# A change to a kernel

A Trainium2 kernel in raw Bass. Each change is traced through the code before it is run; then its result is given, and at the end why.

## The inputs

From the reference program:

~~~python
D_MODEL = 1024
BATCH = 1
SEQ = 512
DEPTH = 1
N_META = 16
CHUNK = 64
N_PAD = CHUNK - N_META
GLA_HEADS = 4
GLA_DK = 128
GLA_DV = 256
GLA_KEY = GLA_HEADS * GLA_DK
GLA_VAL = GLA_HEADS * GLA_DV
GATE_RANK = 16
GATE_TAU = 16.0
SSM_WIDTH = D_MODEL
SSM_GROUP = 16
SSM_GROUPS = SSM_WIDTH // SSM_GROUP
SSM_STATE = 64
D_FF = 4 * D_MODEL
EPS = 1e-6
Q_END = GLA_KEY
K_END = Q_END + GLA_KEY
V_END = K_END + GLA_VAL
R_END = V_END + GLA_VAL
A_END = R_END + GATE_RANK
U_END = A_END + SSM_WIDTH
G1_END = U_END + D_MODEL
IN_WIDTH = G1_END + D_MODEL
N_HEADS = 8
QK_NOPE_DIM = 64
QK_ROPE_DIM = 32
V_HEAD_DIM = 64
Q_LORA_RANK = 384
KV_LORA_RANK = 256
ROPE_BASE = 10000.0
Q_BLOCK = 128
QK_DIM = QK_NOPE_DIM + QK_ROPE_DIM
ATTN_WIDTH = N_HEADS * V_HEAD_DIM
CONV_CHANNELS = 512
CONV_KERNEL = 31
N_GROUPS = 4
EXPERTS_PER_GROUP = 8
TOP_K_IN_GROUP = 2
D_EXPERT = 128
IN_COLS = Q_LORA_RANK + KV_LORA_RANK + QK_ROPE_DIM + 2 * CONV_CHANNELS + 2 * D_MODEL
def setup_inputs(seed=0):
    out = dict(first_inputs(seed))
    for name, value in second_inputs(seed + 1).items():
        if name != "x":
            out[name + "_2"] = value
    return out
def setup_inputs(seed=0):
    import zlib
    import numpy as np
    out = dict(_drawn_inputs(seed))
    spreads = {}
    factors = {'a_re': 8.0,
     'b_re': 3.301,
     'b_im': 3.365,
     'c_re': 3.314,
     'c_im': 3.359,
     'b_glu': 4.515,
     'ada_b_2': 5.447,
     'norm1_g_2': 8.0,
     'norm2_g_2': 8.0,
     'q_norm_g_2': 8.0,
     'w_uq_2': 4.716,
     'kv_norm_g_2': 8.0,
     'conv_b_2': 8.0,
     'conv_ln_g_2': 8.0,
     'conv_ln_b_2': 8.0,
     'router_group_b_2': 8.0,
     'router_expert_b_2': 8.0,
     'final_norm_g_2': 2.754}
    for name, (base, spread) in spreads.items():
        noise = np.random.default_rng([zlib.crc32(name.encode()), seed]).standard_normal(out[name].shape)
        drawn = base * np.exp(spread * noise) if base else spread * noise
        out[name] = __import__('jax').numpy.asarray(drawn.astype(out[name].dtype))
    for name, factor in factors.items():
        out[name] = (out[name] * factor).astype(out[name].dtype)
    return out
~~~

## The kernel

This version passes the check below. Parts that the changes do not touch are left out, as marked.

~~~python
from contextlib import ExitStack
import math
import numpy as np
import concourse.bass as bass
from concourse import mybir
F32 = mybir.dt.float32
I32 = mybir.dt.int32
U32 = mybir.dt.uint32
F32R = mybir.dt.float32r
BF16 = mybir.dt.bfloat16
ALU = mybir.AluOpType
ACT = mybir.ActivationFunctionType
AX = mybir.AxisListType.X
EPS = 1e-6
NT = 528
# ... lines 16 to 56 left out
for _n in range(NB):
    for _p in range(4):
        STREAM += [(_n, "ex", 2 * _p), (_n, "ex", 2 * _p + 1)]
        if _n or _p:
            STREAM.append((_n, "dn", _p - 1) if _p else (_n - 1, "dn", 3))
STREAM.append((NB - 1, "dn", 3))
ROW = 1024 + 8
MC = 128 + 2 * 12 + NB
def program(nc, W, wmoe, mcst, vecs, cst, xT, wal, wgu, bc, rw, posr, posc, xslot, yslot, out):
    ctx = ExitStack()
    with ctx:
        def sbt(name, shape, dt=F32):
            return ctx.enter_context(nc.sbuf_tensor(name, shape, dt))
        def semaphore(name):
            return ctx.enter_context(nc.semaphore(name))
        ENG = ["pe", "act", "dve", "pool", "sp"]
        sem = {e: semaphore("s_" + e) for e in ENG}
# ... lines 74 to 80 stand in the diff
            if w is None:
                return []
            if isinstance(w, tuple):
                return [w]
            return [t for x in w for t in flat(x)]
        def emit(e, fn, w=None, inc=True):
            queue[e].append((flat(w), fn, inc))
            if inc:
                count[e] += 1
            return (sem[e], count[e])
        def now(e):
            return (sem[e], count[e])
        def step(e, fn, w=None):
            return emit(e, fn, [now(e), flat(w)])
        def act(o, i, f, w=None, **kw):
            return step("act", lambda g: g.activation(o, i, f, **kw), w)
        def tt(o, a, b, op, w=None, e="dve"):
            return step(e, lambda g: g.tensor_tensor(o, a, b, op), w)
        def ts(o, a, s1, s2, op0, op1=None, w=None, e="dve"):
            if op1 is None:
                return step(e, lambda g: g.tensor_scalar(o, a, s1, None, op0), w)
            return step(e, lambda g: g.tensor_scalar(o, a, s1, s2, op0, op1), w)
        def stt(o, a, s, b, op0, op1, w=None):
            return step("dve", lambda g: g.scalar_tensor_tensor(out=o, in0=a, scalar=s, in1=b, op0=op0, op1=op1), w)
        def cp(o, i, w=None, e="dve"):
            if e == "act":
                return act(o, i, ACT.Copy, w)
            return step(e, lambda g: g.tensor_copy(o, i), w)
        def red(o, i, op, w=None):
            return step("dve", lambda g: g.tensor_reduce(o, i, AX, op), w)
        def recip(o, i, w=None):
            return step("dve", lambda g: g.reciprocal(o, i), w)
        def zero(o, w=None, e="pool"):
            return step(e, lambda g: g.memset(o, 0.0), w)
        MUL, ADD, SUB, MAX = ALU.mult, ALU.add, ALU.subtract, ALU.max
        def mm(group, w=None):
            for n, (o, l, r, st, sp, *own) in enumerate(group):
                t = emit("pe", lambda g, o=o, l=l, r=r, st=st, sp=sp: g.matmul(
                    o, l, r, start=st, stop=sp, skip_group_check=True), [flat(w) if n == 0 else [], flat(own)],
                    n == len(group) - 1)
            return t
        def mm3(o, ls, rs, first=True, last=True, w=None):
            n = len(ls)
            out = []
            for k, ((lh, ll), (rh, rl)) in enumerate(zip(ls, rs)):
                out += [(o, lh, rh, first and k == 0, False, w[k] if w else None), (o, lh, rl, False, False),
                        (o, ll, rh, False, last and k == n - 1)]
            return out
        def tr(group, w=None):
            w = flat(w)
            for n, (o, i, idt) in enumerate(group):
                t = emit("pe", lambda g, o=o, i=i, idt=idt: g.transpose(o, i, idt), w if n == 0 else None,
                         n == len(group) - 1)
            return t
# ... lines 135 to 137 left out
        def take():
            i = next(j % 8 for j in range(bnext[0], bnext[0] + 8) if bfree[j % 8] != "held")
            bnext[0] = i + 1
            f, bfree[i] = bfree[i], "held"
            return i, banks[i][:, :], f
        def give(i, t):
            bfree[i] = flat(t)
# ... lines 145 to 151 left out
        def load_unit(n, w):
            s = n % RING
            emit("sp", lambda g: g.dma_start(ringt[:, s, :], W[n]).then_inc(s_ring[s], 16), w, False)
# ... lines 155 to 169 left out
        def unit(name, i):
            n = upos[0]
            assert PLAN[n] == (name, i), (PLAN[n], name, i)
            upos[0] += 1
            if name in WHOLE:
                return n, ringt[:, n % RING, :], landed(n)
            if n not in ready:
                split_unit(n)
            m = n + 1
            while m < NU and PLAN[m][0] in WHOLE and m < n + RING - 1:
                m += 1
            if m < NU and PLAN[m][0] not in WHOLE and m not in ready:
                split_unit(m)
            z, t = ready[n]
            return z, wst[:, z], t
        def used(z, t):
            wfree[z] = t
# ... lines 187 to 189 left out
        small = sbt("small", [128, 64])
# ... lines 191 to 200 left out
        def al(*dims, dt=F32, by=("act", "dve", "pool"), top=False):
            size = int(np.prod(dims))
            n = (size + 7) // 8 * 8
            if top:
                at = ARENA - n
                for o, k in sorted(spans, reverse=True):
                    if at >= o + k:
                        break
                    at = min(at, o - n)
            else:
                at = 0
                for o, k in sorted(spans):
                    if o - at >= n:
                        break
                    at = max(at, o + k)
            assert 0 <= at and at + n <= ARENA, (n, sorted(spans))
            spans.append((at, n))
            for o, k, t in freed:
                if o < at + n and at < o + k:
                    for e in by:
                        queue[e].append((t, None, False))
            a = place(at, size, dt)
            if len(dims) == 2:
                a = a.rearrange("p (a b) -> p a b", b=dims[1])
            if len(dims) == 3:
                a = a.rearrange("p (a b c) -> p a b c", b=dims[1], c=dims[2])
            where[id(a)] = (at, n, a)
            return a
        where = {}
        def high_low(a):
            o, n, _ = where[id(a)]
            return place(o, int(np.prod(a.shape[1:])), F32R).rearrange("p (a b) -> p a b", b=a.shape[2])
        def drop(*aps, w=None):
            t = flat([barrier(), flat(w)])
            for a in aps:
                o, n, _ = where.pop(id(a))
                spans.remove((o, n))
                freed.append((o, n, t))
        def vec(name):
            o, n = VOFF[name]
            return vt[:, o:o + n]
        def con(name):
            o, n = COFF[name]
            return ct[:, o:o + n]
        n_ld = [0]
        def ld(o, i, w=None):
            s = semaphore(f"s_ld{n_ld[0]}")
            n_ld[0] += 1
            emit("sp", lambda g: g.dma_start(o, i).then_inc(s, 16), w, False)
            return (s, 16)
        ident, ones = con("ident"), con("ones")
        t_v = ld(vt[:, :], vecs)
        t_c = ld(ct[:, :], cst)
        HT = al(8, NT)
# ... lines 255 to 261 left out
        def split(pair, src, w=None, e="dve"):
            t = act(pair[0], src, ACT.Copy, w)
            return tt(pair[1], src, pair[0].bitcast(F32), SUB, t, e)
        def sum_squares(acc, src, tmp, first, w=None):
            if first:
                return act(acc, src, ACT.Square, w)
            t = act(tmp, src, ACT.Square, [flat(w), now("dve")])
            return tt(acc, acc, tmp, ADD, t)
        def over_partitions(acc, rstd, t, dim):
            i, b, f = take()
            b = b[:, 0:acc.shape[1]]
            tm = mm([(b, ones, acc, True, True)], [t, t_c, f])
            return root(i, b, rstd, tm, dim)
# ... lines 275 to 296 left out
        (ia, ba, _), (ib, bb, _) = take(), take()
# ... lines 298 to 306 left out
        t_xn = split_all(8, lambda k: stt(HT[:, k, :], HT[:, k, :], g[:, k:k + 1], rst, MUL, MUL, [t_r, t_v]),
# ... lines 308 to 311 left out
        def pairs(h, l, lo=0, hi=512, n=8):
            return [(h[:, k, lo:hi], l[:, k, lo:hi]) for k in range(n)]
        xr = pairs(xnh, xnl, 16, NT)
        halves = [(0, 264, pairs(xnh, xnl, 0, 264)), (264, NT, pairs(xnh, xnl, 264, NT))]
        def linear(name, i, evac, rhs, w, nk=8, n=2048):
            z, u, tu = unit(name, i)
            u = u[:, :, 0:n].rearrange("p a (k m) -> p a k m", k=nk)
            per = u.shape[3] // 128
            wk = w if isinstance(w, list) and len(w) == nk else None
            w = None if wk else w
            for j in range(per):
                ls = [(u[:, 0, k, j * 128:(j + 1) * 128], u[:, 1, k, j * 128:(j + 1) * 128]) for k in range(nk)]
                for part in (rhs if isinstance(rhs[0][0], int) else [(None, None, rhs)]):
                    lo, hi, r = part
                    bi, b, f = take()
                    if lo is None:
                        t = mm(mm3(b, ls, r, w=wk), [tu, w, f])
                        give(bi, evac(per * i + j, b, t))
                    else:
                        t = mm(mm3(b[:, 0:hi - lo], ls, r, w=wk), [tu, w, f])
                        give(bi, evac(per * i + j, b[:, 0:hi - lo], t, lo, hi))
            used(z, t)
        zt = al(ROW, top=True)
        t_zt = zero(zt)
        for b_ in range(NB):
            emit("sp", lambda g, b_=b_: g.dma_start(xslot[128 * b_:128 * b_ + 128, :], zt).then_inc(s_clear, 16), t_zt, False)
        drop(zt, w=(s_clear, 16 * NB))
# ... lines 339 to 350 left out
        K = al(4, NT)
# ... lines 352 to 354 left out
        L8i = al(2, 32)
        P32 = al(11, 32)
# ... lines 357 to 400 left out
        for lo, hi, r in halves:
# ... lines 402 to 406 left out
        def log_gate():
            for h in range(4):
                for lo, hi in ((0, 264), (264, NT)):
                    i, b, f = take()
                    b = b[:, 0:hi - lo]
                    tm = mm([(b, wgut[0:16, 128 * h:128 * h + 128], alow[0:16, lo:hi], True, True)], [t_al, t_wgu, f])
# ... lines 413 to 423 left out
        for half in range(2):
            bb_ = [take() for _ in range(5)]
            for kg in range(2):
                z, u, tu = unit("v", 2 * half + kg)
                u = u.rearrange("p a (k m) -> p a k m", k=4)
                rs = [(u[:, 0, k, :], u[:, 1, k, :]) for k in range(4)]
                for m, (i, b, f) in enumerate(bb_):
                    lo, hi = (16 + 128 * m, 144 + 128 * m) if m < 4 else (0, 16)
# ... lines 432 to 444 left out
        O = al(8, 512)
        ex = al(3, NT)
        QK = al(4, 512)
        dc = al(2, 9)
        S = al(8, 256)
# ... lines 450 to 460 left out
        def gla_prepare(h):
# ... lines 462 to 470 left out
            td = tt(d1[:, 0:16], cs[:, 15:16].to_broadcast([128, 16]), cs[:, 0:16], SUB)
# ... lines 472 to 479 left out
            t2 = tt(K[:, h, :], K[:, h, :], d1, MUL, tb)
# ... lines 481 to 484 left out
        def head_norm(h):
            z = h % 2
            i, b, f = take()
            t = mm([(b, ones, QK[:, 2 * z + dv, :], dv == 0, dv == 1) for dv in range(2)], [pe_h[("s", h)], f])
            t = root(i, b, QK[:, 2 * z + 1, :], [t, now("pe")], 256)
            for dv in range(2):
                j = 2 * h + dv
                t_oh[h] = stt(O[:, j, :], O[:, j, :], vec("gla_norm_g")[:, j:j + 1], QK[:, 2 * z + 1, :], MUL, MUL, t)
            pe_h[h] = t_oh[h]
        rt = [LA[:, k, 0:512] for k in range(4)]
        def gate_r(j, b, t):
# ... lines 496 to 503 left out
        for h in range(4):
            z = h % 2
            t1, t2 = ready_h[h]
# ... lines 507 to 554 left out
            if h < 3:
                gla_prepare(h + 1)
                t_ga = [now("act"), now("dve")]
            outs = []
            for dv in range(2):
                i, b, f = take()
# ... lines 561 to 565 left out
                outs.append((i, b, mm(grp, [t_sc, t_s, t2, f])))
            pe_h[("o", h)] = now("pe")
            for dv, (i, b, tm) in enumerate(outs):
                td = cp(O[:, 2 * h + dv, :], b, tm)
                give(i, td)
                sq_ = QK[:, 2 * z + dv, :]
                ta = act(sq_, O[:, 2 * h + dv, :], ACT.Square, td)
            pe_h[("s", h)] = ta
# ... lines 574 to 590 stand in the diff
        tt(tb_, br, b16(fi), MUL)
# ... lines 592 to 606 stand in the diff
            bb = [x[:, 4 * cb:4 * cb + 4, :].unsqueeze(2).to_broadcast([128, 4, 8, 16]) for x in (br, bi_)]
            t1, t2 = [tw[:, k, :].rearrange("p (g j h) -> p g j h", g=4, j=8) for k in range(2)]
            for k, (x, y, op) in enumerate(((0, 1, SUB), (1, 0, ADD))):
                tt(t1, pw[0], bb[x], MUL)
                tt(t2, pw[1], bb[y], MUL)
                for hf in range(2):
                    p = slice(64 * hf, 64 * hf + 64)
                    t = tt(G[k][p, :, :, 16 * hf:16 * hf + 16], t1[p], t2[p], op, [t_z, w])
            return t
        def weights_out(hb, d, w, e):
            def powers(a):
                return a[:, :, 2 * hb:2 * hb + 2].rearrange("p j g -> p g j").unsqueeze(3).to_broadcast([128, 2, 9, 16])
            pr, pi, npr = powers(PW[:, :, 0, :]), powers(PW[:, :, 1, :]), powers(NPW)
            c_r, c_i = [x[:, 2 * hb:2 * hb + 2, :].unsqueeze(2).to_broadcast([128, 2, 9, 16]) for x in (cr, ci)]
            tmp = Pt if e == "pool" else tw
            t1, t2 = [tmp[:, k, 0:288].rearrange("p (g j h) -> p g j h", g=2, j=9) for k in range(2)]
            for k, (x, cx, cy) in enumerate(((pr, c_r, c_i), (npr, c_i, c_r))):
                tt(t1, x, cx, MUL, t_par, e)
                tt(t2, pi, cy, MUL, None, e)
                for hf in range(2):
                    p = slice(64 * hf, 64 * hf + 64)
                    t = tt(d[k][p, :, :, 16 * hf:16 * hf + 16], t1[p], t2[p], SUB, [w, t_z], e)
            return t
# ... lines 630 to 635 stand in the diff
            for q in range(4):
                o = kb_[32 * q:32 * q + 32, 0:256]
                grp += [(o, G[0][:, q, 7, :], D[q // 2][0][:, q % 2, 0:8, :], True, False),
                        (o, G[1][:, q, 7, :], D[q // 2][1][:, q % 2, 0:8, :], False, True)]
            t_kt = after["d"] = mm(grp, [t_d, t_g, f])
            for q in range(4):
                uc = U[32 * q:32 * q + 32, cb, :].rearrange("p (c f l) -> p l f c", f=2, l=4)
                for l in range(4):
                    o = US[q][32 * l:32 * l + 32, :].rearrange("p (f c) -> p f c", f=2)
                    if l % 2:
                        ta = cp(o, uc[:, l], [t_u, after["s"]], "act")
                    else:
                        td = cp(o, uc[:, l], [t_u, after["s"]])
            t_gt = []
            for q in range(4):
                bt, b, f = take()
                t = tr([(b[:, 128 * (2 * k + hf):128 * (2 * k + hf) + 128], G[k][:, q, 4 * hf:4 * hf + 4, :], ident)
# ... lines 653 to 661 left out
            if cb < 7:
                t_d = [weights_out(2 * cb + 2 + k, D[k], after["d"], "pool") for k in range(2)]
                t_g = weights_in(cb + 1, after["g"])
            b0, s0, f0 = take()
            b1, s1, f1 = take()
            for q in range(4):
                t = mm([(s[:, 66 * q:66 * q + 66], GT[q][:, 2 * k + hf, :], US[q][:, 66 * hf:66 * hf + 66], hf == 0, hf == 1)
                        for k, s in ((0, s0), (1, s1)) for hf in range(2)], [ta, td, t_gt[q], f0, f1])
            after["s"] = t
            ux = U[:, cb, 16:NT].rearrange("p (c s) -> p c s", s=8)
            by, b, f = take()
            yv = b.rearrange("p (c s) -> p c s", s=8)
            after["y"] = ty = mm([(yv[:, :, s:8], KT[:, s, :], ux[:, :, 0:8 - s], s == 0, s == 7) for s in range(8)],
                                 [tk, t_u, f])
            for k, (i, s) in enumerate(((b0, s0), (b1, s1))):
                o = SX[:, 1:67, k, 4 * cb:4 * cb + 4].rearrange("p c q -> p q c")
                give(i, cp(o, s[:, 0:264].rearrange("p (q c) -> p q c", q=4), t))
            give(by, stt(U[:, cb, 16:NT], U[:, cb, 16:NT], vec("d_skip")[:, cb:cb + 1], b, MUL, ADD, [ty, ta]))
        drop(G[0], G[1], KT, *GT, *US)
# ... lines 681 to 691 stand in the diff
        t_o = now("pool")
        for i in range(4):
            linear("zg", i, lambda j, b, t: act(SZ[:, j, :], b, ACT.Sigmoid, t), xr, t_xn)
        drop(LA)
        t_zg = now("act")
        for _ in range(2):
            D.append([al(2, 9, 32, by=("pool", "dve")) for _ in range(2)])
# ... lines 699 to 705 stand in the diff
            ts(x, x, 0.044715, 1.0, MUL, ADD, t)
            t = tt(x, x, y, MUL)
            t = act(x, x, ACT.Sigmoid, t, scale=2 * math.sqrt(2 / math.pi))
# ... lines 709 to 715 stand in the diff
            for half in range(2):
                d = D[(2 * cb + half) % 4]
                grp = []
                for q in (2 * half, 2 * half + 1):
                    for s in range(8):
                        o = yv[32 * q:32 * q + 32, :, s]
                        for k in range(2):
                            grp.append((o, d[k][:, q % 2, s + 1, :], SX[:, 2:66, k, 4 * cb + q], s == 0 and k == 0, k == 1))
                t = mm(grp, [td[half], t_sx, f])
                dread[(2 * cb + half) % 4] = t
            if cb < 7:
                td = out_weights(cb + 1)
            give(by, tt(U[:, cb, 16:NT], U[:, cb, 16:NT], b, ADD, t))
            gelu(cb)
        low[0] = "dve"
        drop(*D[0], *D[1], *D[2], *D[3], Pt, SX, tkeep, PW, NPW, L8i, BC, gt)
# ... lines 732 to 765 left out
        XR = al(8, 512, by=("sp",))
        t_xr = [ld(XR[:, 4 * i:4 * i + 4, :], xT[:, 4 * i:4 * i + 4, 16:NT]) for i in range(2)]
        X = XR
        nrm = al(4, 512, by=("act", "dve"))
        rs = nrm[:, 3, :]
# ... lines 771 to 774 left out
        def add_norm(Z, g, w):
# ... lines 776 to 778 left out
            for k in range(8):
                t1 = stt(Z[:, k, :], Z[:, k, :], g[:, k:k + 1], rs, MUL, MUL, [t, w])
                t2 = tt(X[:, k, :], X[:, k, :], Z[:, k, :], ADD, t1, "pool" if k % 2 else "dve")
# ... lines 782 to 784 left out
        Z = al(8, 512, by=("act", "dve"))
# ... lines 786 to 810 left out
        def ada_unit():
            i = PLAN[upos[0]][1]
            n, u, tu = unit("ada", i)
# ... lines 814 to 819 left out
            if k == 7:
                bi, b, f = take()
                tm = mm([(b[:, j:j + 1], adab[:, 128 * j:128 * j + 128], ones[:, 0:1], True, True) for j in range(16)], [t, f])
                give(bi, tt(adat[:, 16 * q:16 * q + 16], b[:, 0:16], vec("ada_b_2")[:, 16 * q:16 * q + 16], ADD, tm))
        for hf in range(2):
            for i in range(16):
# ... lines 826 to 829 left out
                else:
                    c, kg = (i - 8) // 2, (i - 8) % 2
                    z, u, tu = unit("f2", 8 * hf + i - 8)
# ... lines 833 to 835 left out
                    for j, (bi, b, f) in enumerate(pair):
# ... lines 837 to 839 left out
                        if kg == 1:
# ... lines 841 to 843 left out
                            else:
                                t2 = tt(o, o, b, ADD, [t, now("act")])
# ... lines 846 to 855 left out
        ada = [adat[:, 8 * k:8 * k + 8] for k in range(6)]
        g1, g2 = small[:, 8:16], small[:, 56:64]
        for gs, gn, sc in ((g1, "norm1_g_2", ada[1]), (g2, "norm2_g_2", ada[4])):
# ... lines 859 to 864 left out
        t_hb = split_all(
# ... lines 866 to 869 left out
        hb = pairs(hh, hl)
        LAT = al(5, 512, by=("act",), top=True)
        KP = al(2, 512, by=("dve",))
        TR = al(3, 512, by=("dve", "act"))
        CU = al(4, 542, by=("act", "pool"))
        CA = al(4, 512, by=("act", "dve"))
        kpe = al(512, by=("dve",))
# ... lines 877 to 880 left out
        t_z = zero(CU[:, :, 0:30])
# ... lines 882 to 902 left out
        def e_cin(j, b, t):
            if j < 4:
                return cp(CA[:, j, :], b, t, "act")
            o = CU[:, j - 4, 30:542]
            t = act(o, b, ACT.Sigmoid, [t, t_z])
            tt(o, o, CA[:, j - 4, :], MUL, t)
            return t
        for i in range(4):
            linear("cin", i, e_cin, hb, t_hb)
        cw = vec("conv_w_2").rearrange("p (c k) -> p c k", k=31)
        CO = CA
        def convolve(c):
            for k in range(31):
                i = CU[:, c, k:k + 512]
                if k == 0:
                    t = ts(CO[:, c, :], i, cw[:, c, 0:1], vec("conv_b_2")[:, c:c + 1], MUL, ADD)
# ... lines 919 to 925 stand in the diff
        t_lat0 = now("act")
        acc = al(2, 512, by=("act",))
        t_sq = []
        for lo, n in ((0, 3), (3, 2)):
# ... lines 930 to 947 stand in the diff
        t_ga = now("act")
        low[0] = "dve"
        drop(hh, hl, CU)
        QH = al(8, 512, by=("act", "dve"))
        KH = al(8, 512, by=("act", "pool"))
        V2 = al(4, 512, by=("act",))
        cp(KH[64:96, :, :], kpe[64:96, :].unsqueeze(1).to_broadcast([32, 8, 512]), t_kpe0, "pool")
        t_kpe = now("pool")
        def e_q(h, b, t):
# ... lines 957 to 989 stand in the diff
        t_pt = [None, None]
        sc, probs, t_as = {}, {}, []
        def scores(h):
# ... lines 993 to 1004 stand in the diff
                red(mx, p, MAX)
                t = ts(mx, mx, -1.0, None, MUL)
                probs[h].append(act(p, p, ACT.Exp, t, bias=mx, accum_out=sm))
# ... lines 1008 to 1014 stand in the diff
            t = ts(CO[:, c, :], CO[:, c, :], vec("conv_ln_g_2")[:, c:c + 1], vec("conv_ln_b_2")[:, c:c + 1], MUL, ADD)
            ta = act(nrm[:, c % 2, :], CO[:, c, :], ACT.Sigmoid, t)
# ... lines 1017 to 1023 stand in the diff
            t_p = normalise(h)
            if h < 7:
# ... lines 1026 to 1032 stand in the diff
            if h < 7:
                soften(h + 1)
# ... lines 1035 to 1048 stand in the diff
        for i in range(2):
            linear("oa", i, lambda j, b, t: tt(GA[:, j, :], b, GA[:, j, :], MUL, [t, t_ga]), pairs(ath, atl, n=4), t_as, 4)
        t_mx = []
        def e_yc(j, b, t):
            t1 = tt(GC[:, j, :], b, GC[:, j, :], MUL, [t, t_ga])
            t = tt(GA[:, j, :], GA[:, j, :], GC[:, j, :], ADD)
            t_mx.append(split((mh[:, j, :], ml[:, j, :]), GA[:, j, :], t))
            return t1
        for i in range(2):
            linear("oc", i, e_yc, pairs(cvh, cvl, n=4), t_cv, 4)
        def e_res(j, b, t):
            t = stt(X[:, j, :], b, ada[2][:, j:j + 1], X[:, j, :], MUL, ADD, t)
            sum_squares(nrm[:, 2, :], X[:, j, :], nrm[:, j % 2, :], j == 0, t)
            return t
        for i in range(4):
            linear("wo2", i, e_res, pairs(mh, ml), t_mx)
        t_rs = over_partitions(nrm[:, 2, :], rs, [now("dve"), now("act")], 1024)
        drop(QH, cvh, cvl, mh, GA, GC, CA, MKf)
        HB = al(8, 512, by=("dve", "act"))
# ... lines 1068 to 1074 left out
        t_hb = t_hbs[7]
# ... lines 1076 to 1086 left out
        HT = al(4, ROW, by=("act", "dve"))
# ... lines 1088 to 1115 left out
        gm, km, sg_, gv, m1, m2, sw_ = [piece(4) for _ in range(7)]
# ... lines 1117 to 1143 left out
        blk, off, mult = MCT[:, 152:152 + NB], MCT[:, 128:140], MCT[:, 140:152]
        ts(bgr, blk, s4[:, 1:2], None, ALU.is_ge)
        for q in (2, 3):
            stt(bgr, blk, s4[:, q:q + 1], bgr, ALU.is_ge, ADD)
        tt(ixf, bgr.unsqueeze(2).to_broadcast([128, NB, 12]), mult.unsqueeze(1).to_broadcast([128, NB, 12]), MUL)
        tt(ixf, ixf, off.unsqueeze(1).to_broadcast([128, NB, 12]), ADD)
        t_ix = cp(IX[:, 4:4 + NB * 12], ixf.rearrange("p b u -> p (b u)"))
        ts(s128, s4, 128.0, None, MUL)
# ... lines 1152 to 1154 left out
        cp(IX[:, 0:4], sl)
        LE = L[:, :, 4:36].rearrange("p m (g e) -> p m e g", g=4)
        tt(tmp4, LE, og_.unsqueeze(2).to_broadcast([128, 4, 8, 4]), MUL)
        red(es, tmp4, ADD)
        red(m1, es, MAX)
        t = tt(exx, es, bc_(m1, 8), SUB)
        act(eg, eg, ACT.Exp, t)
# ... lines 1162 to 1167 stand in the diff
        first_max(o2, es2, m2, 8, con("rev8"))
        tt(o1, o1, o2, ADD)
        tt(wn, exx, o1, MUL, t_e)
        red(sg_, eg, ADD)
        recip(gv, sg_)
        red(sw_, wn, ADD)
        recip(sw_, sw_)
        tt(sw_, sw_, gv, MUL)
        tt(wn, wn, bc_(sw_, 8), MUL)
        t_wn = cp(HT[:, :, 1024:ROW], wn)
        def indexed(c):
            return bass.IndirectOffsetOnAxis(ap=IX[:, c:c + 1].bitcast(U32), axis=0)
        XS = al(2, ROW, by=("sp",))
        XH, XL = [al(8, 128, dt=F32R, by=("act",)) for _ in range(2)], [al(8, 128, dt=F32R, by=("dve",)) for _ in range(2)]
        GX = al(2, 2048, by=("pool",))
        w3 = al(2, 2048, dt=F32R, by=("act", "dve"))
        YS = al(2, 512, by=("act", "dve"))
# ... lines 1185 to 1192 left out
        def gather(n, w=None):
            z, (k, kind, i) = n % 5, STREAM[n]
            c = 4 + 12 * k + COLS.index((kind, i))
            emit("pool", lambda g: g.indirect_dma_start(slots[z], None, wmoe, indexed(c)).then_inc(s_gat[z], 16),
# ... lines 1197 to 1217 left out
        for m in range(4):
            emit("pool", lambda g, m=m: g.indirect_dma_start(xslot, indexed(m), HT[:, m, :], None).then_inc(s_scat, 16),
# ... lines 1220 to 1224 left out
        def load_block(n):
            z = n % 2
            emit("sp", lambda g: g.dma_start(XS[:, z, :], xslot[128 * n:128 * n + 128, :]).then_inc(s_xs[z], 16),
                 [(s_scat, 64), xread[z]], False)
        t_xt = {}
        def turn_block(n):
            z = n % 2
            for hf in range(2):
                i, b, f = take()
                t = tr([(b[:, 128 * k:128 * k + 128], XS[:, z, 512 * hf + 128 * k:512 * hf + 128 * k + 128], ident)
                        for k in range(4)], [(s_xs[z], 16 * (n // 2 + 1)), f])
                b = b.rearrange("p (k m) -> p k m", k=4)
                ta = act(XH[z][:, 4 * hf:4 * hf + 4, :], b, ACT.Copy, [t, tread[z]])
                t2 = tt(XL[z][:, 4 * hf:4 * hf + 4, :], b, XH[z][:, 4 * hf:4 * hf + 4, :].bitcast(F32), SUB, ta)
                give(i, t2)
# ... lines 1240 to 1245 stand in the diff
            u = u.rearrange("p a (k m) -> p a k m", k=4)
            if kh == 0:
                state["g", p] = take()
            i, b, f = state["g", p]
            ls = [(XH[z][:, 4 * kh + k, :], XL[z][:, 4 * kh + k, :]) for k in range(4)]
            t = mm(mm3(b, ls, [(u[:, 0, k, :], u[:, 1, k, :]) for k in range(4)], kh == 0, kh == 1),
                   [tu, t_xt[n], f if kh == 0 else None])
            pfree[y] = t
            tread[z] = t
            if kh:
                gu = b.rearrange("p (e x m) -> p e x m", e=2, x=2)
                d = PD[:, p % 2, :].rearrange("p (x e m) -> p x e m", x=2, e=2)
                ta = act(d[:, 0], gu[:, :, 0, :], ACT.Sigmoid, [t, hfree[p % 2]])
                tt(d[:, 0], d[:, 0], gu[:, :, 0, :], MUL, ta)
                t = tt(d[:, 0], d[:, 0], gu[:, :, 1, :], MUL)
                give(i, t)
                c = XS[:, z, 1024 + 2 * p:1026 + 2 * p].unsqueeze(2).to_broadcast([128, 2, 128])
                state["h", p] = xread[z] = tt(d[:, 0], d[:, 0], c, MUL)
        def turn_hidden(p):
            z = p % 2
            i, b, f = take()
            hfree[z] = t = tr([(b[:, 128 * e:128 * e + 128], PD[:, z, 128 * e:128 * e + 128], ident) for e in range(2)],
# ... lines 1268 to 1270 left out
            give(i, state["t", p])
        def down(n, p):
            z = p % 2
            y, u, tu = moe_unit(n, "dn", p)
            u = u.rearrange("p a (e m) -> p a e m", e=2)
            if p == 0:
                state["y"] = [take(), take()]
            for hf, (i, b, f) in enumerate(state["y"]):
                ls = [(TH[:, z, 128 * e:128 * e + 128], TL[:, z, 128 * e:128 * e + 128]) for e in range(2)]
                cols = slice(512 * hf, 512 * hf + 512)
# ... lines 1281 to 1287 stand in the diff
            if p == 3:
                emit("sp", lambda g: g.dma_start(yslot[128 * n:128 * n + 128, :], YS.rearrange("p a m -> p (a m)"))
                     .then_inc(s_y, 16), [state["o", 0], state["o", 1]], False)
        load_block(0)
        load_block(1)
        turn_block(0)
        for n in range(NB):
            for p in range(4):
                gate_up(n, p, 0)
                if p:
                    turn_hidden(p - 1)
                elif n:
                    turn_hidden(3)
                gate_up(n, p, 1)
                if p:
# ... lines 1303 to 1308 stand in the diff
                    turn_block(n + 1)
# ... lines 1310 to 1332 stand in the diff
        def play(e, g):
            seen = {}
            for w, fn, inc in queue[e]:
                for s, v in w:
                    if v > seen.get(s.name, 0):
# ... lines 1338 to 1344 left out
        def _(g):
            play("pe", g)
        @block.scalar
        def _(g):
            play("act", g)
        @block.vector
        def _(g):
            play("dve", g)
        @block.gpsimd
        def _(g):
            play("pool", g)
        @block.sync
        def _(g):
            play("sp", g)
def lay(w, n):
    K, N = w.shape
# ... lines 1361 to 1378 left out
    for n, (kind, q) in enumerate(COLS):
# ... lines 1380 to 1382 left out
    return np.concatenate([c[n] for n, _ in CST], axis=1).astype(np.float32), m.astype(np.float32)
def layout(a):
# ... lines 1385 to 1406 left out
    kv = a["w_ukv_2"][0].reshape(256, 8, 128)
# ... lines 1408 to 1426 left out
    b3 = lambda t: t.reshape(32, 128, 16).transpose(1, 0, 2).reshape(128, 512)
    c3 = lambda t: b3(t.transpose(0, 2, 1))
    bc = np.stack([b3(a["b_re"][0]), b3(a["b_im"][0]), c3(a["c_re"][0]), c3(a["c_im"][0])], axis=1)
    xT = np.concatenate([a["meta_tokens"], a["x"][0]], axis=0).T.reshape(8, 128, NT).transpose(1, 0, 2)
    rw = np.concatenate([a["router_group_w_2"][0], a["router_expert_w_2"][0]], axis=1)
    pos = a["positions_2"].reshape(512)
    three = lambda w: w.reshape(-1, 128, w.shape[1]).transpose(1, 0, 2)
    return {"W": W, "wmoe": np.concatenate([ex, dn]), "mcst": mcst, "vecs": vecs, "cst": cst, "xT": xT, "wal": three(a["w_in"][0][:, 3072:3088]),
            "wgu": a["w_gate_up"][0], "bc": bc, "rw": three(rw),
            "posr": np.broadcast_to(pos, (128, 512)), "posc": pos.reshape(4, 128).T}
def kernel(**inputs):
    import concourse.bacc as _bacc
    from concourse.bass_utils import run_bass_kernel_spmd as _run
    arrays = {k: np.ascontiguousarray(v) for k, v in layout({k: np.asarray(v) for k, v in inputs.items()}).items()}
    nc = _bacc.Bacc("TRN2", target_bir_lowering=False, num_devices=1)
    args = {k: nc.dram_tensor(f"in_{k}", v.shape, mybir.dt.from_np(v.dtype), kind="ExternalInput").ap()
# ... lines 1443 to 1450 stand in the diff
~~~

## The check

Each version is built for the chip and then run in the instruction-level simulator with its race detector on. The run must end, and the outputs must be finite and agree with the reference within bounds. A version can fail by a data race, a semaphore race, a deadlock, NaN or inf, wrong values, a read of memory that it has not written, or a refusal by the build. The simulator fills memory that was never written with NaN and refuses most reads of bytes that still belong to an earlier tile.

## Change 1, to the kernel above

~~~diff
--- before.py
+++ after.py
@@ -74,7 +74,8 @@
         s_ring = [semaphore(f"s_ring{i}") for i in range(RING)]
         s_gat = [semaphore(f"s_gat{i}") for i in range(5)]
         s_xs = [semaphore(f"s_xs{i}") for i in range(2)]
-        s_clear, s_scat, s_y, s_back, s_out = [semaphore("s_" + n) for n in ("clear", "scat", "y", "back", "out")]
+        s_back = [semaphore(f"s_back{i}") for i in range(4)]
+        s_clear, s_scat, s_y, s_out = [semaphore("s_" + n) for n in ("clear", "scat", "y", "out")]
         queue = {e: [] for e in ENG}
         count = {e: 0 for e in ENG}
         def flat(w):
@@ -574,17 +575,20 @@
             if h == 0:
                 ssm_parameters()
         drop(K, Q, VV, VM, ex, dc, S, SC, kst, ksm)
-        head_norm(3)
-        drop(QK)
-        SX = al(67, 2, 32)
         BC = al(4, 512, by=("sp",))
         t_bc = ld(BC, bc)
         tkeep = al(2, 512)
+        G = [al(4, 8, 32) for _ in range(2)]
+        D = [[al(2, 9, 32, top=True) for _ in range(2)] for _ in range(2)]
+        Pt = al(2, 288)
+        KT = al(8, 128, top=True)
+        t_z = [zero(a) for a in G + D[1] + D[0] + [KT]][-1]
         br, bi_, cr, ci = [BC[:, k, :].rearrange("p (g h) -> p g h", h=16) for k in range(4)]
         tw = tkeep
         ta_, tb_ = [tw[:, k, :].rearrange("p (g h) -> p g h", h=16) for k in range(2)]
         def b16(a):
             return a.unsqueeze(2).to_broadcast([128, 32, 16])
+        linear("r", 1, gate_r, xr, t_xn)
         tt(ta_, br, b16(fr), MUL, t_bc)
         tt(tb_, bi_, b16(fi), MUL)
         tt(ta_, ta_, tb_, SUB)
@@ -592,15 +596,6 @@
         cp(br, ta_)
         tt(ta_, bi_, b16(fr), MUL)
         t_par = tt(bi_, ta_, tb_, ADD)
-        drop(P32)
-        G = [al(4, 8, 32) for _ in range(2)]
-        D = [[al(2, 9, 32, top=True) for _ in range(2)] for _ in range(2)]
-        Pt = al(2, 288)
-        KT = al(8, 128)
-        linear("r", 1, gate_r, xr, t_xn)
-        GT = [al(4, 128) for _ in range(4)]
-        US = [al(132) for _ in range(4)]
-        t_z = [[zero(a) for a in D[0] + D[1]][-1], [zero(a, None, "dve") for a in G + [KT]][-1]]
         def weights_in(cb, w):
             pw = [PW[:, 7::-1, k, 4 * cb:4 * cb + 4].rearrange("p j g -> p g j").unsqueeze(3).to_broadcast([128, 4, 8, 16])
                   for k in range(2)]
@@ -630,6 +625,11 @@
         after = {"g": None, "d": None, "s": None, "y": None}
         t_d = [weights_out(0, D[0], None, "dve"), weights_out(1, D[1], None, "pool")]
         t_g = weights_in(0, None)
+        head_norm(3)
+        drop(QK, P32)
+        SX = al(67, 2, 32)
+        GT = [al(4, 128) for _ in range(4)]
+        US = [al(132) for _ in range(4)]
         for cb in range(8):
             bk, kb_, f = take()
             grp = []
@@ -681,11 +681,14 @@
         SZ = al(8, 512, by=("act",))
         sw = [tw[:, k, 0:64].rearrange("p (a g) -> p a g", a=2) for k in range(2)]
         l8 = PW[:, 8:9, 0, :].to_broadcast([128, 2, 32])
+        t_sx = now("dve")
         for c in range(1, 65):
-            tt(sw[0], SX[:, c], l8, MUL)
-            tt(sw[1], SX[:, c, ::-1, :], L8i, MUL)
-            tt(SX[:, c + 1], SX[:, c + 1], sw[0], ADD)
-            t_sx = tt(SX[:, c + 1], SX[:, c + 1], sw[1], ADD)
+            m0 = emit("dve", lambda g, c=c: g.tensor_tensor(sw[0], SX[:, c], l8, MUL), t_sx)
+            m1 = emit("dve", lambda g, c=c: g.tensor_tensor(sw[1], SX[:, c, ::-1, :], L8i, MUL), t_sx)
+            a0 = emit("dve", lambda g, c=c: g.tensor_tensor(SX[:, c + 1], SX[:, c + 1], sw[0], ADD), m0)
+            t_sx = emit("dve", lambda g, c=c: g.tensor_tensor(SX[:, c + 1], SX[:, c + 1], sw[1], ADD), [a0, m1])
+        dread = [after["d"], after["d"], None, None]
+        td0 = [weights_out(hb, D[hb], dread[hb], "pool") for hb in range(2)]
         low[0] = "pool"
         for i in range(2, 4):
             linear("r", i, gate_r, xr, t_xn)
@@ -699,7 +702,6 @@
             for a in D[-1]:
                 t_z = zero(a)
         gt = al(2, 512, by=("act", "dve"))
-        dread = [after["d"], after["d"], None, None]
         def gelu(j):
             y, x = U[:, j, 16:NT], gt[:, j % 2, :]
             t = act(x, y, ACT.Square, now("dve"))
@@ -709,7 +711,7 @@
             tt(y, x, y, MUL, t)
         def out_weights(cb):
             return [weights_out(hb, D[hb % 4], dread[hb % 4], "dve" if hb % 2 else "pool") for hb in (2 * cb, 2 * cb + 1)]
-        td = out_weights(0)
+        td = td0
         for cb in range(8):
             by, b, f = take()
             yv = b.rearrange("p (c s) -> p c s", s=8)
@@ -919,7 +921,6 @@
                 else:
                     t = stt(CO[:, c, :], i, cw[:, c, k:k + 1], CO[:, c, :], MUL, ADD)
             return t
-        convolve(0)
         for i in range(3):
             linear("lat", i, e_lat, hb, t_hb)
         t_kpe0 = now("dve")
@@ -930,18 +931,22 @@
             for k in range(n):
                 t = sum_squares(acc[:, lo // 3, :], LAT[:, lo + k, :], nrm[:, k % 2, :], k == 0, t_lat0)
             t_sq.append(t)
-        lh, ll = al(5, 512, dt=F32R, by=("act",)), al(5, 512, dt=F32R, by=("dve",))
+        convolve(0)
+        GA = al(8, 512, by=("act",))
+        def gates_a(i):
+            linear("ga", i, lambda j, b, t: act(GA[:, j, :], b, ACT.Sigmoid, t), hb, t_hb)
+        gates_a(0)
+        lat = {lo: (al(n, 512, dt=F32R, by=("act",)), al(n, 512, dt=F32R, by=("dve",))) for lo, n in ((3, 2), (0, 3))}
         for lo, n, name, dim in ((0, 3, "q_norm_g_2", 384), (3, 2, "kv_norm_g_2", 256)):
-            t = over_partitions(acc[:, lo // 3, :], rs, [t_sq[lo // 3], now("dve")], dim)
+            t = over_partitions(acc[:, lo // 3, :], rs, t_sq[lo // 3], dim)
+            gates_a(1 + lo // 3)
             for k in range(n):
                 t = stt(LAT[:, lo + k, :], LAT[:, lo + k, :], vec(name)[:, k:k + 1], rs, MUL, MUL, t)
-                t_lat = split((lh[:, lo + k, :], ll[:, lo + k, :]), LAT[:, lo + k, :], t)
+                t_lat = split((lat[lo][0][:, k, :], lat[lo][1][:, k, :]), LAT[:, lo + k, :], t)
         drop(LAT, acc)
         for c in range(1, 4):
             t_co = convolve(c)
-        GA = al(8, 512, by=("act",))
-        for i in range(4):
-            linear("ga", i, lambda j, b, t: act(GA[:, j, :], b, ACT.Sigmoid, t), hb, t_hb)
+        gates_a(3)
         GC = al(8, 512, by=("act",))
         for i in range(4):
             linear("gc", i, lambda j, b, t: act(GC[:, j, :], b, ACT.Sigmoid, t), hb, t_hb)
@@ -957,33 +962,21 @@
             ta = cp(QH[0:64, h, :], b[0:64, :], t, "act")
             return [ta, rope(QH[64:96, h, :], b, t)]
         for i in range(2):
-            linear("uq", i, e_q, pairs(lh, ll, n=3), t_lat, 3, 1536)
-        i, b, f = take()
-        tm = mm([(b, ones, CO[:, c, :], c == 0, c == 3) for c in range(4)], [t_co, f])
-        for c in range(4):
-            t = stt(CO[:, c, :], b, -1.0 / 512, CO[:, c, :], MUL, ADD, [tm, now("pe")])
-        give(i, t)
-        z, u, tu = unit("kv", 0)
+            linear("uq", i, e_q, pairs(*lat[0], n=3), t_lat, 3, 1536)
+        t_rope = now("dve")
+        zkv, u, tu = unit("kv", 0)
         u = u.rearrange("p a (k m) -> p a k m", k=2)
-        kvp = pairs(lh[:, 3:5], ll[:, 3:5], n=2)
+        kvp = pairs(*lat[3], n=2)
         for h in range(8):
             i, b, f = take()
             ls = [(u[:, 0, k, 64 * h:64 * h + 64], u[:, 1, k, 64 * h:64 * h + 64]) for k in range(2)]
             t = mm(mm3(b[0:64, :], ls, kvp), [tu, t_lat, f])
             give(i, cp(KH[0:64, h, :], b[0:64, :], t, "act"))
-        for m in range(4):
-            i, b, f = take()
-            r = [(u[:, 0, k, 512:1024], u[:, 1, k, 512:1024]) for k in range(2)]
-            t = mm(mm3(b, [(x[:, 128 * m:128 * m + 128], y[:, 128 * m:128 * m + 128]) for x, y in kvp], r), [f])
-            give(i, cp(V2[:, m, :], b, t, "act"))
-        used(z, t)
-        t_qkv = [now("act"), now("dve"), t_kpe]
-        for c in range(4):
-            t_sq = sum_squares(nrm[:, 2, :], CO[:, c, :], nrm[:, c % 2, :], c == 0, t)
-        drop(lh, ll, KP, TR, kpe)
+        t_qk = [now("act"), t_rope, t_kpe]
+        drop(KP, TR, kpe, *lat[0])
         QF = high_low(QH)
         ath, atl = QF[:, 0::2, :], QF[:, 1::2, :]
-        PB = [al(4, 512, by=("dve", "act")) for _ in range(2)]
+        PB = [[al(512, by=("dve", "act")) for _ in range(4)] for _ in range(2)]
         PT = [al(512, by=("act",)) for _ in range(4)]
         st = small[:, 16:32].rearrange("p (z c) -> p z c", z=2)
         scale = 96.0 ** -0.5
@@ -993,12 +986,12 @@
             sc[h] = []
             for m in range(4):
                 i, b, f = take()
-                sc[h].append((i, b, mm([(b, QH[0:96, h, 128 * m:128 * m + 128], KH[0:96, h, :], True, True)], [t_qkv, f])))
+                sc[h].append((i, b, mm([(b, QH[0:96, h, 128 * m:128 * m + 128], KH[0:96, h, :], True, True)], [t_qk, f])))
         def soften(h):
             z = h % 2
             probs[h] = []
             for m, (i, b, t) in enumerate(sc[h]):
-                p = PB[z][:, m, :]
+                p = PB[z][m]
                 t = stt(p, b, scale, MK[:, m, :], MUL, ADD, [t, t_pt[z]])
                 give(i, t)
                 mx, sm = st[:, z, m:m + 1], st[:, z, 4 + m:5 + m]
@@ -1008,7 +1001,7 @@
         def normalise(h):
             z = h % 2
             t = recip(st[:, z, 4:8], st[:, z, 4:8], probs[h][3])
-            return [ts(PB[z][:, m, :], PB[z][:, m, :], st[:, z, 4 + m:5 + m], None, MUL, None, t, "pool" if m % 2 else "dve")
+            return [ts(PB[z][m], PB[z][m], st[:, z, 4 + m:5 + m], None, MUL, None, t, "pool" if m % 2 else "dve")
                     for m in range(4)]
         def conv_out(c):
             tt(CO[:, c, :], CO[:, c, :], rs, MUL, t_cr)
@@ -1017,7 +1010,15 @@
             return tt(CO[:, c, :], CO[:, c, :], nrm[:, c % 2, :], MUL, ta, "pool")
         scores(0)
         soften(0)
-        t_cr = over_partitions(nrm[:, 2, :], rs, t_sq, 512)
+        for m in range(4):
+            i, b, f = take()
+            r = [(u[:, 0, k, 512:1024], u[:, 1, k, 512:1024]) for k in range(2)]
+            t = mm(mm3(b, [(x[:, 128 * m:128 * m + 128], y[:, 128 * m:128 * m + 128]) for x, y in kvp], r), [f])
+            t_v2 = cp(V2[:, m, :], b, t, "act")
+            give(i, t_v2)
+        used(zkv, t)
+        im, bm, f = take()
+        t_mean = mm([(bm, ones, CO[:, c, :], c == 0, c == 3) for c in range(4)], [t_co, f])
         t_pv = None
         for h in range(8):
             z = h % 2
@@ -1026,7 +1027,7 @@
                 scores(h + 1)
             for kb in range(4):
                 i, b, f = take()
-                t_pt[z] = tr([(b[:, 128 * m:128 * m + 128], PB[z][:, m, 128 * kb:128 * kb + 128], ident) for m in range(4)],
+                t_pt[z] = tr([(b[:, 128 * m:128 * m + 128], PB[z][m][:, 128 * kb:128 * kb + 128], ident) for m in range(4)],
                              [t_p, f])
                 t = cp(PT[kb], b, [t_pt[z], t_pv], "act")
                 give(i, t)
@@ -1035,14 +1036,22 @@
             if h % 2 == 0:
                 ia, ba, fa = take()
             o = ba[64 * (h % 2):64 * (h % 2) + 64, :]
-            t_pv = mm([(o, V2[:, kb, 64 * h:64 * h + 64], PT[kb], kb == 0, kb == 3) for kb in range(4)], [t, fa])
+            t_pv = mm([(o, V2[:, kb, 64 * h:64 * h + 64], PT[kb], kb == 0, kb == 3) for kb in range(4)], [t, t_v2, fa])
             if h % 2:
                 t = act(ath[:, h // 2, :], ba, ACT.Copy, t_pv)
                 t_as.append(tt(atl[:, h // 2, :], ba, ath[:, h // 2, :].bitcast(F32), SUB, t))
                 give(ia, t_as[-1])
-            if h in (1, 3, 4, 5):
-                t_cs = conv_out((1, 3, 4, 5).index(h))
-        drop(KH, V2, PB[0], PB[1], *PT)
+            if h == 0:
+                for c in range(4):
+                    t = stt(CO[:, c, :], bm, -1.0 / 512, CO[:, c, :], MUL, ADD, t_mean)
+                give(im, t)
+                for c in range(4):
+                    t_sq = sum_squares(nrm[:, 2, :], CO[:, c, :], nrm[:, c % 2, :], c == 0, t)
+            elif h == 1:
+                t_cr = over_partitions(nrm[:, 2, :], rs, t_sq, 512)
+            elif h < 6:
+                t_cs = conv_out(h - 2)
+        drop(*lat[3], KH, V2, *PB[0], *PB[1], *PT)
         cvh, cvl = al(4, 512, dt=F32R, by=("act",)), al(4, 512, dt=F32R, by=("dve",))
         t_cv = split_all(4, lambda k: t_cs, *halves_of(cvh, cvl, CO), eng=("dve",))
         mh, ml = al(8, 512, dt=F32R, by=("act",)), high_low(GA)
@@ -1162,6 +1171,7 @@
         t_e = act(exx, exx, ACT.Exp)
         turn_tokens(2)
         t_ht = turn_tokens(3)
+        drop(HB)
         first_max(o1, es, m1, 8, con("rev8"))
         stt(es2, o1, BIG, es, MUL, ADD)
         red(m2, es2, MAX)
@@ -1240,6 +1250,26 @@
             t_xt[n] = t2
         hfree = [None, None]
         state = {}
+        XTK = al(4, 1024, by=("act",))
+        ROWS = al(2, 1024, by=("act",))
+        dg = al(2, 128, by=("dve",))
+        dread = [None, None]
+        def spread(o, v):
+            for hf in range(2):
+                i, b, f = take()
+                for j in range(4):
+                    t = ts(dg[:, j % 2, :], ident, v[:, 4 * hf + j:4 * hf + j + 1], None, MUL, None, dread[j % 2])
+                    dread[j % 2] = t = mm([(b[:, 128 * j:128 * j + 128], ones, dg[:, j % 2, :], True, True)], [t, f])
+                t = cp(o[:, 512 * hf:512 * hf + 512], b, t, "act")
+                give(i, t)
+            return t
+        def turn_residual(m):
+            for hf in range(2):
+                i, b, f = take()
+                t = tr([(b[:, 128 * k:128 * k + 128], X[:, 4 * hf + k, 128 * m:128 * m + 128], ident) for k in range(4)], f)
+                t = cp(XTK[:, m, 512 * hf:512 * hf + 512], b, t, "act")
+                give(i, t)
+            return t
         def gate_up(n, p, kh):
             z = n % 2
             y, u, tu = moe_unit(n, "ex", 2 * p + kh)
@@ -1281,7 +1311,7 @@
                 t = mm(mm3(b, ls, [(u[:, 0, e, cols], u[:, 1, e, cols]) for e in range(2)], p == 0, p == 3),
                        [tu, state["t", p], f if p == 0 else None])
                 if p == 3:
-                    to = cp(YS[:, hf, :], b, [t, (s_y, 16 * n)], "dve" if hf else "act")
+                    to = tt(YS[:, hf, :], b, ROWS[:, 0, cols], MUL, [t, t_rows, (s_y, 16 * n)])
                     give(i, to)
                     state["o", hf] = to
             pfree[y] = state["d", z] = t
@@ -1303,6 +1333,11 @@
                     down(n, p - 1)
                 elif n:
                     down(n - 1, 3)
+                if p == 1 and n == 0:
+                    spread(ROWS[:, 0, :], ada[5])
+                    t_rows = spread(ROWS[:, 1, :], vec("final_norm_g_2"))
+                if p == 1 and 0 < n < 5:
+                    t_xtk = turn_residual(n - 1)
                 if p == 0 and 0 < n < NB - 1:
                     load_block(n + 1)
                 if p == 2 and n < NB - 1:
@@ -1310,23 +1345,23 @@
         turn_hidden(3)
         down(NB - 1, 3)
         for m in range(4):
-            emit("pool", lambda g, m=m: g.indirect_dma_start(HT[:, m, 0:1024], None, yslot, indexed(m)).then_inc(s_back, 16),
+            emit("pool", lambda g, m=m: g.indirect_dma_start(HT[:, m, 0:1024], None, yslot, indexed(m)).then_inc(s_back[m], 16),
                  [(s_y, 16 * NB), (s_scat, 64)], False)
-        ac = [take() for _ in range(8)]
-        for j, (i, b, f) in enumerate(ac):
-            t = tr([(b[:, 128 * m:128 * m + 128], HT[:, m, 128 * j:128 * j + 128], ident) for m in range(4)],
-                   [(s_back, 64), f])
-            ac[j] = (i, b, t)
-        for j, (i, b, t) in enumerate(ac):
-            t2 = stt(X[:, j, :], b, ada[5][:, j:j + 1], X[:, j, :], MUL, ADD, t)
-            give(i, t2)
-            t3 = sum_squares(nrm[:, 2, :], X[:, j, :], nrm[:, j % 2, :], j == 0, t2)
-        t = over_partitions(nrm[:, 2, :], rs, [t3, t2], 1024)
-        g = vec("final_norm_g_2")
-        for k in range(8):
-            t = stt(X[:, k, :], X[:, k, :], g[:, k:k + 1], rs, MUL, MUL, t)
-            if k % 2:
-                emit("sp", lambda g, k=k: g.dma_start(out[:, k - 1:k + 1, :], X[:, k - 1:k + 1, :]).then_inc(s_out, 16), t, False)
+        ss = small[:, 32:40]
+        def finish(m, w):
+            y = HT[:, m, 0:1024]
+            r = recip(ss[:, 4 + m:5 + m], ss[:, m:m + 1], w)
+            t = stt(y, y, ss[:, 4 + m:5 + m], ROWS[:, 1, :], MUL, MUL, [r, t_rows])
+            emit("sp", lambda g: g.dma_start(out[128 * m:128 * m + 128, :], y).then_inc(s_out, 16), t, False)
+        for m in range(4):
+            y = HT[:, m, 0:1024]
+            t = tt(y, y, XTK[:, m, :], ADD, [(s_back[m], 16), t_xtk])
+            act(XTK[:, m, :], y, ACT.Square, t, accum_out=ss[:, m:m + 1])
+            t = act(ss[:, m:m + 1], ss[:, m:m + 1], ACT.Sqrt, scale=1.0 / 1024, bias=con("eps"))
+            if m:
+                finish(m - 1, t_sd)
+            t_sd = now("act")
+        finish(3, t_sd)
         emit("sp", None, [(s_out, 64)], False)
         assert upos[0] == NU
         block = ctx.enter_context(nc.Block())
@@ -1443,8 +1478,7 @@
             for k, v in arrays.items()}
     args["xslot"] = nc.dram_tensor("xslot", (128 * NB, ROW), F32, kind="Internal").ap()
     args["yslot"] = nc.dram_tensor("yslot", (128 * NB, 1024), F32, kind="Internal").ap()
-    args["out"] = nc.dram_tensor("out_T", (128, 8, 512), F32, kind="ExternalOutput").ap()
+    args["out"] = nc.dram_tensor("out_y", (512, 1024), F32, kind="ExternalOutput").ap()
     program(nc, **args)
     r = _run(nc, [{f"in_{k}": v for k, v in arrays.items()}], core_ids=[0])
-    got = r.results[0]["out_T"]
-    return np.ascontiguousarray(got.transpose(2, 1, 0).reshape(1, 512, 1024))
+    return np.ascontiguousarray(r.results[0]["out_y"].reshape(1, 512, 1024))
~~~

### Trace

1. The diff in order.
   - `s_back` becomes four semaphores.
   - SSM setup: G, D, Pt, KT are allocated and zeroed on Pool earlier. `linear("r", 1)` moves up. `head_norm(3)` and the drops of QK and P32 move below the first weights, with SX, GT, US after them.
   - The scan drops the per-step chain. `td0` runs on Pool.
   - Latent part: `convolve(0)` moves later, the "ga" units interleave, lh/ll become `lat`, and `over_partitions` loses `now("dve")`.
   - Attention: V2, mean and variance move after `soften(0)`. PB becomes eight tiles.
   - MoE: `drop(HB)`, new XTK, ROWS, dg. YS is scaled on DVE.
   - The tail works on token rows, and the output is [512, 1024].

2. Semaphores. Each `s_back[m]` receives one increment of 16 and its reader waits `(s_back[m], 16)`, so no other DMA can meet that wait. The Trainium skill's DMA page says only the full 16 shows that all data has landed, which this respects. `s_out` still gets four increments of 16 against 64.

3. SSM zeroing. `t_z` is now the last Pool memset over `G + D[1] + D[0] + [KT]`; `step` chains each on `now("pool")`, so it covers all nine. `weights_out` and `weights_in` carry `t_z` in their last `tt`. Does the KT write still follow its memset? `t_kt` waits `t_d, t_g`, and those follow `t_z`. Any evacuation of that bank into KT follows `t_kt`.

4. P32 and QK. fr and fi are read in the `tt(ta_, br, b16(fr)...)` lines, before `drop(QK, P32)`. `head_norm(3)` reads QK slots 2 and 3 before that drop, and `drop` stores a barrier which the later `al` queues on act, dve and pool. SX, GT and US are written by those engines. Unit r 1 covers j = 2, 3, which is head 1, not head 3. Unit order is unchanged because `head_norm` takes no unit. The body of `gate_r` is left out.

5. Scan. c=1: m0 and m1 wait `now("dve")`, which covers the SX copies (`cp` defaults to dve) and the last uses of tw. a0 waits m0, and the last add waits `[a0, m1]`. c=2: m0 rewrites sw[0] after the previous last add, which waited for a0, the reader of sw[0]. Can a0 collide with m1 in flight? a0 writes SX[2]; m1 reads SX[1] and writes sw[1], so the bytes are disjoint. c=64 writes SX[65], and SX has 67 rows. The VectorE page warns that a same-engine read-after-write needs a semaphore; every such pair has one here.

6. `td0`. Both calls use "pool", so the temporary is Pt, never the tw that sw occupies. They wait `after["d"]`, the last matmul reading D. In the later loop hb = 2, 3 use D[2], D[3] under the newer `t_z`. PW and the c tensors are ready through `t_par`. `dread` is rebound only much later, after its first users were emitted.

7. Latent norm. Without `now("dve")`, may ScalarE's root overwrite rs while the first pass still reads it? `root` is left out, but any act write is queued after the first pass's three `split` calls. Each starts with an act op that waits its `stt`, the reader of rs, so the k=2 copy stands between. `t_sq` values are DVE tokens (n is 3 and 2). nrm scratch waits `now("dve")` inside `sum_squares`. The gates run 0, 1, 2, 3, in PLAN order. A full arena sum cannot be formed. Locally, GA + lat + LAT + acc is 4096+5120+2560+1024 = 12800 words, below the later GA + GC + lat of 13312.

8. Attention inputs. `t_qk` has act, the DVE count after uq, and `t_kpe`; no DVE write of QH or KH follows `t_rope` before the scores. V2 is guarded by the new `t_v2` in the `t_pv` wait. The "kv" weights stay until `used(zkv, t)`, and no `unit` call falls between. lat[3] is dropped only after the heads.

9. Banks in head 0: im held, four scores for head 1, one transpose, one ia: at most 7 of 8. `give(im, t)` uses the last `stt` reading bm. From h=1, ia plus four scores plus one is 6. `t_mean` increments on the last of its four matmuls, so overwriting CO after it is ordered.

10. Variance: h=0 squares, h=1 root, h=2..5 `conv_out(0..3)`. Does act at c=2 rewrite nrm[:, 0] while Pool still reads it from c=0? Between them, head 3's `normalise` puts Pool ops behind that read, the transposes wait `t_p`, and act's PT copies wait the transposes. It is ordered. The rs readers of the latent pass were already waited for by act.

11. `spread`: `ones` stationary and a diagonal moving operand give v[m] on all partitions. dg[j % 2] is rewritten only after `dread[j % 2]`, its matmul. Four column groups of one bank each start; since clearing touches bits, not data (PSUM page), the earlier columns stay. `t_rows`, the last act copy, covers both rows by the act chain. It is assigned at n=0, p=1, and first used by `down(0, 3)` at n=1, p=0.

12. `turn_residual` passes only f. Who orders X? The earlier `over_partitions(..., [now("dve"), now("act")], 1024)` made PE wait past the last `e_res` write. n=1..4 fills m=0..3; NB is left out, but four groups over 512 tokens need up to seven blocks of 128. HB is dropped after `turn_tokens(3)` with a barrier; XTK and ROWS are written by act, dg by dve, matching their `by`.

13. Tail. m=0: DVE adds XTK after `(s_back[0], 16)` and `t_xtk`; act squares into XTK with the sum in ss[:, 0]; sqrt; `t_sd`. m=1: `finish(0, t_sd)` uses the sqrt of m=0, since `t_sd` is rebound afterwards. `finish(3)` closes. The gathers into HT wait `(s_scat, 64)`. Both `indexed(m)` and the X columns place token 128m+p on partition p, so the rows match the output DMA. The scale by ada[5] happens before the store, once per column.

14. Weighing: no fault follows from the printed lines. The riskiest new access is the rs rewrite in the second latent norm, closed by the act op in each `split` waiting its `stt`. Residual risk lies in the unseen arena total, `gate_r` and `con("eps")`. The forecast is a pass.

Verdict before the run: it passes the check (chance of passing: 77 in 100).

### Result

The version passed the check.

## Why change 1 passed

A near version failed with a data race:

~~~text
RaceCondition: Single-core race (core 0)
WRITE(a131_179) without proper synchronization with prior op READ(a131_179) which is PE instruction #6569, but this WRITE is only synchronized with PE instructions through #6568.
Prior Instruction I-7285 :  PE Matmult wait:S[s_dve]>=1474 out=[dt.float32@bank6_set+256:[[512, 128], [1, 128]]] in=[dt.float32@a131_179_set:[[256, 128], [1, 128]], dt.float32@cst_set+128:[[927, 128], [1, 128]]] start_tensor_calc=True stop_tensor_calc=True tile_size=(128, 128) tile_position=(0, 0)  update:S[s_pe]++1
[cut]
~~~

From that version to this one:

~~~diff
--- before.py
+++ after.py
@@ -1254,11 +1254,11 @@
         ROWS = al(2, 1024, by=("act",))
         dg = al(2, 128, by=("dve",))
+        dread = [None, None]
         def spread(o, v):
-            d = [None, None]
             for hf in range(2):
                 i, b, f = take()
                 for j in range(4):
-                    t = ts(dg[:, j % 2, :], ident, v[:, 4 * hf + j:4 * hf + j + 1], None, MUL, None, d[j % 2])
-                    d[j % 2] = t = mm([(b[:, 128 * j:128 * j + 128], ones, dg[:, j % 2, :], True, True)], [t, f])
+                    t = ts(dg[:, j % 2, :], ident, v[:, 4 * hf + j:4 * hf + j + 1], None, MUL, None, dread[j % 2])
+                    dread[j % 2] = t = mm([(b[:, 128 * j:128 * j + 128], ones, dg[:, j % 2, :], True, True)], [t, f])
                 t = cp(o[:, 512 * hf:512 * hf + 512], b, t, "act")
                 give(i, t)
~~~

The fragile place is the two-slot `dg`, shared by two calls of `spread`. `ts` chains only on `now("dve")`, so the DVE write of `dg[:, j % 2, :]` needs an explicit wait on the PE matmul that last read that slot. `dread = [None, None]` stands outside `spread`. The second call's j=0 and j=1 writes therefore wait for the first call's hf=1 matmuls j=2 and j=3.

The near version made `d = [None, None]` inside each call, so the second call's first writes passed `None`. Its message fits this. The read operand is slot 0 of a tile with row 256, the size of `al(2, 128)`, and the output starts at +256, which is `128 * j` for j=2. Each `mm` there increments once. DVE's last write, j=3, waited on matmul j=1; if that is #6568, j=2 is #6569, the unordered read. The part of the message shown does not print the writer or the call, so the pair is likely the second call's j=0 write against the first call's hf=1, j=2 read. The rule comes from code and message: a write must wait for the other engine's last reader, across calls too.

On a chip. No chip run of this version is shown, and a pass in the simulator leaves that open.

The trace in hindsight. The forecast was right. Step 11 decided it: "dg[j % 2] is rewritten only after `dread[j % 2]`, its matmul" is true, but it did not walk from the first call into the second, where the near version failed. Step 14 named the rs rewrite as the riskiest access instead.

Step 3 is false in "it covers all nine": `G + D[1] + D[0] + [KT]` is 2+2+2+1, seven memsets; its conclusion stands. Step 1 is wrong on one point too: Pt is allocated there, but it is not in that list and is not zeroed.

Steps 4, 7 and 12 touched left-out lines: the body of `gate_r`, `root` with the arena total, and NB. The pass settles for the checker the doubts about arena space, `gate_r` and `con("eps")`.

To carry over. When a helper that reuses a small buffer across engines is called more than once, check that its record of last readers survives from one call to the next, and trace the first write of the second call.
